# Down projection: more seven-product row pairs, and low halves of some weight units formed by accumulating Pool DMAs

A Trainium2 kernel in raw Bass, reviewed for correctness before it was run.

## The reference

~~~python
import jax, jax.numpy as jnp
from jax import lax
import numpy as np
D_MODEL = 2048
BATCH = 1
SEQ = 256
DEPTH = 1
D_POOL = D_MODEL // 2
POOL_WINDOWS = (2, 4, 8, 16)
POOL_GROUPS = len(POOL_WINDOWS)
POOL_GW = D_POOL // POOL_GROUPS
D_HGRN = D_MODEL // 2
HGRN_HEAD_DIM = 128
HGRN_HEADS = D_HGRN // HGRN_HEAD_DIM
CHUNK = 64
D_IN = D_POOL + 4 * D_HGRN + 2 * D_MODEL
D_FF = ((8 * D_MODEL // 3 + 127) // 128) * 128
CONV_WIDTH = 3
PLE_DIM = 256
EPS = 1e-6
kernel_name = "hybrid_pool_hgrn2_gated_block"
def rms_norm(x, w):
    xf = x.astype(jnp.float32)
    y = xf * lax.rsqrt(jnp.mean(xf * xf, axis=-1, keepdims=True) + EPS)
    return (y * w.astype(jnp.float32)).astype(x.dtype)
def multiscale_pool(u, w_mix, scale):
    B, S, _ = u.shape
    uf = u.astype(jnp.float32)
    cs0 = jnp.concatenate([jnp.zeros((B, 1, D_POOL), jnp.float32), jnp.cumsum(uf, axis=1)], axis=1)
    pos = jnp.arange(1, S + 1, dtype=jnp.float32)
    outs = []
    for g, w in enumerate(POOL_WINDOWS):
        c0 = cs0[..., g * POOL_GW:(g + 1) * POOL_GW]
        upper = c0[:, 1:]
        lower = jnp.concatenate([jnp.zeros((B, w - 1, POOL_GW), jnp.float32), c0[:, :S - w + 1]], axis=1)
        cnt = jnp.minimum(pos, float(w))[None, :, None]
        outs.append((upper - lower) / cnt)
    pooled = jnp.stack(outs, axis=2)
    d = (pooled - uf.reshape(B, S, POOL_GROUPS, POOL_GW)).astype(u.dtype)
    y = jnp.einsum('bsgc,gcd->bsgd', d, w_mix).reshape(B, S, D_POOL)
    return y * scale
def hgrn2(q, f_logit, inp, g, lb, norm_w):
    B, S, _ = q.shape
    H, Dh, C = HGRN_HEADS, HGRN_HEAD_DIM, CHUNK
    N = S // C
    f32 = jnp.float32
    lbf = lb.astype(f32)
    fl = f_logit.astype(f32)
    f = lbf + (1.0 - lbf) * jax.nn.sigmoid(fl)
    log_f = jnp.log(f)
    k = (1.0 - lbf) * jax.nn.sigmoid(-fl)
    def to_chunks(t):
        t = t.astype(f32).reshape(B, N, C, H, Dh)
        return jnp.transpose(t, (1, 0, 3, 2, 4))
    qc, kc, vc = to_chunks(q), to_chunks(k), to_chunks(inp)
    bc = jnp.cumsum(to_chunks(log_f), axis=-2)
    mask = jnp.tril(jnp.ones((C, C), dtype=bool))[:, :, None]
    def step(state, xs):
        q_, k_, v_, b_ = xs
        o_inter = jnp.einsum('bhtk,bhkv->bhtv', q_ * jnp.exp(b_), state)
        diff = b_[:, :, :, None, :] - b_[:, :, None, :, :]
        decay = jnp.exp(jnp.where(mask, diff, -jnp.inf))
        scores = jnp.einsum('bhtk,bhtsk,bhsk->bhts', q_, decay, k_)
        o = o_inter + jnp.einsum('bhts,bhsv->bhtv', scores, v_)
        b_last = b_[:, :, -1:, :]
        new_state = jnp.exp(b_last[:, :, 0, :])[..., None] * state + \
            jnp.einsum('bhsk,bhsv->bhkv', k_ * jnp.exp(b_last - b_), v_)
        return new_state, o
    state0 = jnp.zeros((B, H, Dh, Dh), f32)
    _, o = lax.scan(step, state0, (qc, kc, vc, bc))
    o = jnp.transpose(o, (1, 0, 3, 2, 4)).reshape(B, S, H, Dh)
    o = o * lax.rsqrt(jnp.mean(o * o, axis=-1, keepdims=True) + EPS)
    o = o * norm_w.astype(f32).reshape(H, Dh)
    o = o.reshape(B, S, D_HGRN) * jax.nn.silu(g.astype(f32))
    return o.astype(q.dtype)
def causal_depthwise_conv(z, w, b):
    S = z.shape[1]
    zp = jnp.pad(z, ((0, 0), (CONV_WIDTH - 1, 0), (0, 0)))
    y = b
    for j in range(CONV_WIDTH):
        y = y + w[j] * zp[:, j:j + S]
    return y
def setup_inputs(seed: int = 0) -> dict:
    key = jax.random.key(seed)
    ks = jax.random.split(key, 24)
    f32 = jnp.float32
    def nrm(k, shape, scale):
        return jax.random.normal(k, shape, f32) * scale
    L = DEPTH
    return {
        "x": nrm(ks[0], (BATCH, SEQ, D_MODEL), 1.0),
        "p": nrm(ks[1], (DEPTH, BATCH, SEQ, PLE_DIM), 1.0),
        "ln_mix_w": 1.0 + nrm(ks[2], (L, D_MODEL), 0.02),
        "w_in": nrm(ks[3], (L, D_MODEL, D_IN), D_MODEL ** -0.5),
        "pool_mix_w": nrm(ks[4], (L, POOL_GROUPS, POOL_GW, POOL_GW), POOL_GW ** -0.5),
        "pool_scale": 1.0 + nrm(ks[5], (L, D_POOL), 0.02),
        "hgrn_lb_logits": nrm(ks[6], (DEPTH + 1, D_HGRN), 0.1),
        "hgrn_norm_w": 1.0 + nrm(ks[7], (L, D_HGRN), 0.02),
        "w_branch_a": nrm(ks[8], (L, D_POOL, D_MODEL), D_POOL ** -0.5),
        "w_branch_b": nrm(ks[9], (L, D_HGRN, D_MODEL), D_HGRN ** -0.5),
        "w_out": nrm(ks[10], (L, D_MODEL, D_MODEL), D_MODEL ** -0.5),
        "ln_ffn_w": 1.0 + nrm(ks[11], (L, D_MODEL), 0.02),
        "w_up": nrm(ks[12], (L, D_MODEL, 2 * D_FF), D_MODEL ** -0.5),
        "conv_w": nrm(ks[13], (L, CONV_WIDTH, 2 * D_FF), CONV_WIDTH ** -0.5),
        "conv_b": nrm(ks[14], (L, 2 * D_FF), 0.01),
        "w_down": nrm(ks[15], (L, D_FF, D_MODEL), D_FF ** -0.5),
        "ln_ple_w": 1.0 + nrm(ks[16], (L, D_MODEL), 0.02),
        "w_ple_gate": nrm(ks[17], (L, D_MODEL, D_MODEL), D_MODEL ** -0.5),
        "w_ple": nrm(ks[18], (L, PLE_DIM, D_MODEL), PLE_DIM ** -0.5),
        "ln_final_w": 1.0 + nrm(ks[19], (D_MODEL,), 0.02),
    }
def reference(x, p, ln_mix_w, w_in, pool_mix_w, pool_scale, hgrn_lb_logits, hgrn_norm_w,
              w_branch_a, w_branch_b, w_out, ln_ffn_w, w_up, conv_w, conv_b, w_down,
              ln_ple_w, w_ple_gate, w_ple, ln_final_w):
    lb_all = jnp.cumsum(jax.nn.softmax(hgrn_lb_logits.astype(jnp.float32), axis=0), axis=0)
    split_idx = [D_POOL + j * D_HGRN for j in range(5)] + [D_POOL + 4 * D_HGRN + D_MODEL]
    for i in range(DEPTH):
        h = rms_norm(x, ln_mix_w[i])
        proj = h @ w_in[i]
        u_pool, q, f_logit, inp, g, gate_a, gate_b = jnp.split(proj, split_idx, axis=-1)
        y_a = multiscale_pool(u_pool, pool_mix_w[i], pool_scale[i]) @ w_branch_a[i]
        y_b = hgrn2(q, f_logit, inp, g, lb_all[i], hgrn_norm_w[i]) @ w_branch_b[i]
        merged = jax.nn.sigmoid(gate_a) * y_a + jax.nn.sigmoid(gate_b) * y_b
        x = x + merged @ w_out[i]
        h2 = rms_norm(x, ln_ffn_w[i])
        u = causal_depthwise_conv(h2 @ w_up[i], conv_w[i], conv_b[i])
        u_gate, u_val = jnp.split(u, 2, axis=-1)
        x = x + (jax.nn.silu(u_gate) * u_val) @ w_down[i]
        h3 = rms_norm(x, ln_ple_w[i])
        x = x + jax.nn.sigmoid(h3 @ w_ple_gate[i]) * (p[i] @ w_ple[i])
    return rms_norm(x, ln_final_w)
_drawn_inputs = setup_inputs
def setup_inputs(seed=0):
    import zlib
    import numpy as np
    out = dict(_drawn_inputs(seed))
    spreads = {}
    factors = {'ln_mix_w': 3.473,
     'pool_scale': 59.1,
     'hgrn_norm_w': 78.232,
     'ln_ffn_w': 14.316,
     'conv_b': 27.988,
     'ln_ple_w': 200.0,
     'ln_final_w': 24.504,
     'w_ple_gate': 22.832,
     'p': 8.0,
     'w_ple': 8.0}
    for name, (base, spread) in spreads.items():
        noise = np.random.default_rng([zlib.crc32(name.encode()), seed]).standard_normal(out[name].shape)
        drawn = base * np.exp(spread * noise) if base else spread * noise
        out[name] = __import__('jax').numpy.asarray(drawn.astype(out[name].dtype))
    for name, factor in factors.items():
        out[name] = (out[name] * factor).astype(out[name].dtype)
    return out
~~~

## The kernel before

This version passed the check below.

Parts that the change does not touch are left out, as marked.

~~~python
from contextlib import ExitStack
import concourse.bass as bass
import numpy as np
from concourse import mybir
ALU = mybir.AluOpType
ACT = mybir.ActivationFunctionType
AX_X = mybir.AxisListType.X
F32 = mybir.dt.float32
F32R = mybir.dt.float32r
I32 = mybir.dt.int32
P = 128
SEQ = 256
TB = SEQ // P
D = 2048
KD = D // P
D_POOL = 1024
D_HGRN = 1024
WINDOWS = (2, 4, 8, 16)
GW = D_POOL // len(WINDOWS)
HEADS = 8
CHUNK = 64
D_IN = D_POOL + 4 * D_HGRN + 2 * D
D_FF = ((8 * D // 3 + 127) // 128) * 128
KF = D_FF // P
PLE = 256
EPS = 1e-6
NCOL = 512
NQ = D // NCOL
FW = NCOL // 2
LAST_FW = D_FF % FW
HALVES = (64, 32, 16, 8, 4)
NEAR = HALVES[-1]
LAST = len(HALVES) + 1
STEPS = LAST + 1
LN_MIN = 2.0 ** -62
NEAR_MASK = len(HALVES) * P
RING = 4
LEAD = RING - 1
UK = KD // 2
UB = D_POOL // P // 2
UD = (KF + 1) // 2
NUP = (D_FF + FW - 1) // FW
MIX = 10 * UK
WOUT = MIX + NQ * 2 * (UK + UB)
UP = WOUT + NQ * UK
DOWN = UP + NUP * UK
GATE = DOWN + NQ * UD
UNITS = GATE + NQ * (UK + 1)
C_MIX = 10
C_WOUT = C_MIX + 4 * NQ
C_UP = C_WOUT + NQ
C_DOWN = C_UP + NUP
C_GATE = C_DOWN + NQ
COL_Q, COL_F, COL_I, COL_G = (D_POOL + j * D_HGRN for j in range(4))
COL_GA = D_POOL + 4 * D_HGRN
COL_GB = COL_GA + D
PROJ = [c + NCOL * g for g in range(2) for c in (COL_Q, COL_F, COL_I, COL_G)] + [0, NCOL]
END = [UK * (c + 1) for c in range(10)]
LEVEL0 = [END[4 * g + 1] + 5 + 2 * g for g in range(2)]
PV = [LEVEL0[g] + 26 for g in range(2)]
OBT = [PV[g] + 4 + 2 * g for g in range(2)]
# ... lines 62 to 67 left out
OUT_ORDER = ([(i, a) for a in range(2) for i in range(2)] + [(i, a) for i in range(2, UK - 2) for a in range(2)]
# ... lines 69 to 71 left out
def out_slot(n):
    return WOUT + 2 * UK * (n // 2) + 2 * UK - 2 + 2 * (n % 2)
X1_LAG = (2, 2, 1, 2)
def up_slot(j):
    return UP + UK * (j + 1)
def down_slot(n):
    return DOWN + 2 * UD * (n // 2) + 2 * UD - 1 + n % 2
def down_unit(p, i, a=0):
    return DOWN + 2 * UD * p + 2 * i + a
SEVEN_AT = ((5, 8, 11, 14, 17), (5, 8, 11, 14, 17))
GATES_AT = (1, 3, 5)
OUT_AT = ((2, 4), (3,))
N_GATES = len(GATES_AT) * (NQ - 1)
N_OUTS = sum(map(len, OUT_AT))
SEVENS = ([gate_unit(n, i) for n in range(1, NQ) for i in GATES_AT] + [out_unit(p, i) for p in range(2) for i in OUT_AT[p]]
          + [down_unit(p, i) for p in range(2) for i in SEVEN_AT[p]])
SEVEN = {u: q for q, u in enumerate(SEVENS)}
OUT_FORMS = [2, 4, 3]
DOWN_FORMS = len(GATES_AT) + len(OUT_FORMS)
FORM = ([f for n in range(1, NQ) for f in range(len(GATES_AT))] + [len(GATES_AT) + OUT_FORMS.index(i) for p in range(2) for i in OUT_AT[p]]
        + [DOWN_FORMS + q for q in range(len(SEVENS) - N_GATES - N_OUTS)])
N_FORMS = FORM[-1] + 1
SUMS_AT = {MIX + 2 * UK - 5 + 3 * f: f for f in range(len(GATES_AT))}
SUMS_AT.update((WOUT + at, len(GATES_AT) + f) for f, at in enumerate([-12, -9, 12]))
SUMS_AT.update((max(u - 4, DOWN + UK), FORM[q]) for u, q in SEVEN.items() if u >= DOWN)
FIRST_FORM_AT = min(s for s in SUMS_AT if s >= DOWN)
N_SEVEN = [N_GATES + N_OUTS + len(SEVEN_AT[0]), len(SEVENS)]
COMBINED_OUT = 4 * (NQ - 1)
COMBINED0 = COMBINED_OUT + 16
def gate_slot(n):
    return GATE + (UK + 1) * n + UK
def ple_slot(n):
    return gate_slot(n) + 1
def chunk_end(c):
    if c < C_MIX:
        return END[c]
    if c < C_WOUT:
        return merge_slot((c - C_MIX) // 4, (c - C_MIX) % 4)
    if c < C_UP:
# ... lines 111 to 116 left out
P_T = GATE + 4
X_TOK_AT = [gate_unit(NQ - 1, UK) + 2 * n + 4 for n in range(NQ)]
MIX_AT = [END[8] + 11, END[9] + 9]
PAD = max(WINDOWS)
SQ_AT = 6
MS_AT = SQ_AT + 4
STORE0 = MS_AT + 3
AUX_USES = sorted(
# ... lines 125 to 134 left out
AUX = {name: a for a, (_, name) in enumerate(AUX_USES)}
AUX_AT = {}
# ... lines 137 to 139 left out
VECS = [("ln_mix", KD), ("ln_ffn", KD), ("ln_ple", KD), ("pool_scale", 8), ("hgrn_norm", 8), ("lb", 16)]
VCOL = {}
# ... lines 142 to 145 left out
NVEC = _n
UP_PAIRS = (NUP - 2) // 2
X2_AT = {down_slot(n) + 2: n for n in range(NQ)}
MT_AT = {merge_slot(n, 3) + 2: n for n in range(NQ)}
GATES_COMBINE_AT = [gate_unit(n, GATES_AT[-1]) + 5 for n in range(NQ)]
OUT_COMBINE_AT = [out_unit(p, OUT_AT[p][-1]) + 5 for p in range(2)]
COMBINE_AT = [down_slot(2 * p) - 4 for p in range(2)]
SPLIT_TB = 3
def up_tile(j):
    return max(2 * j - 1, 0)
FILL = 312
def plus(base, per, it):
    return base if it is None else it * per + base
def build(nc, x, x_t, p_t, vecs, convs, w_in, pool_mix_w, w_branch_a, w_branch_b, w_out, w_up, w_down,
          w_ple_gate, w_ple, ln_final_w, ident_c, levels_c, counts_c, out):
    with ExitStack() as ctx:
        def sem(name):
            return ctx.enter_context(nc.semaphore(name))
        def sb(name, shape, dt=F32, where=ctx):
            return where.enter_context(nc.sbuf_tensor(name, shape, dt))
# ... lines 166 to 239 left out
        cv = sb("cv", [P, 4, SEQ], F32, up_tmp)
        act_sig = sb("act_sig", [P, 2, SEQ], F32, up_tmp)
        act = sb("act", [P, 2, SEQ], F32, up_tmp)
        rB = sb("rB", [P, SEQ], F32, up_tmp)
        up_tmp.close()
        w_sums = sb("w_sums", [P, 4, NCOL], F32, ffn)
        a_sums = sb("a_sums", [P, 2, SEQ], F32, ffn)
        a_sums_hi = sb("a_sums_hi", [P, 2, 4, P], F32R, ffn)
        a_sums_lo = sb("a_sums_lo", [P, 2, 4, P], F32R, ffn)
        ffn.close()
        w_sums_hi, w_sums_lo = (xT[:, KD // 2 + 4 * k:KD // 2 + 4 * (k + 1), :, :].rearrange("p k h t -> p (k h t)")
                                .rearrange("p (a n) -> p a n", n=NCOL) for k in range(2))
        last = ExitStack()
        lnf = sb("lnf", [P, D], F32, last)
        sig_g = sb("sig_g", [P, TB, NCOL], F32, last)
        p_raw = sb("p_raw", [P, 2, SEQ], F32, last)
        pT_hi = sb("pT_hi", [P, 2, SEQ], F32R, last)
        pT_lo = sb("pT_lo", [P, 2, SEQ], F32R, last)
        last.close()
        main = ctx.enter_context(nc.psum_tensor("main", [P, 2, TB, NCOL], F32))
        aux = ctx.enter_context(nc.psum_tensor("aux", [P, 2, 2 * NCOL], F32))
        raw_full = [sem(f"raw_full{r}") for r in range(RING)]
        hi_full = sem("hi_full")
        lo_full = sem("lo_full")
        units_done = sem("units_done")
        aux_ready = sem("aux_ready")
        x_in = [sem(f"x_in{i}") for i in range(UK)]
        raw_half = [sem(f"raw_half{r}") for r in range(RING)]
        junk_set, first_hi, hi_half, lo_half = map(sem, ("junk_set", "first_hi", "hi_half", "lo_half"))
        sq_part, sum_part = sem("sq_part"), sem("sum_part")
        const_in, vec_in, conv_in, tok_in, late_in, p_in, lnf_in, out_done = map(
            sem, ("const_in", "vec_in", "conv_in", "tok_in", "late_in", "p_in", "lnf_in", "out_done"))
        lb_ready, scan_keep_set, half_set = map(sem, ("lb_ready", "scan_keep_set", "half_set"))
        xT_hi_ready, xT_ready = map(sem, ("xT_hi_ready", "xT_ready"))
# ... lines 274 to 306 left out
            return w[0].rearrange("(k p) n -> p k n", p=P)
        w_in_v, w_a_v, w_b_v, w_out_v = map(row_tiles, (w_in, w_branch_a, w_branch_b, w_out))
        w_up_v, w_down_v, w_pg_v, w_ple_v = map(row_tiles, (w_up, w_down, w_ple_gate, w_ple))
        def aux_flat(name):
            return aux[:, AUX[name] % 2, :]
        def aux_blocks(name, n=4):
            return aux[:, AUX[name] % 2, 0:n * SEQ].rearrange("p (b t) -> p b t", t=SEQ)
        def aux_arrived(eng, name, it=None):
            eng.wait_ge(aux_ready, plus(AUX[name] + 1, 2, it))
        def chunk_done(eng, c, it=None):
            eng.wait_ge(units_done, plus(chunk_end(c), 2 * UK, it))
        def main_acc(c, tb, width=NCOL):
            if C_MIX <= c < C_WOUT and (c - C_MIX) % 4 >= 2:
                return aux[:, 1 - (c - C_MIX) % 2, tb * NCOL:tb * NCOL + width]
            return main[:, c % 2, tb, 0:width]
        def gate_product(k):
            return aux[:, 1 - k % 2, (k // 2) * NCOL:(k // 2 + 1) * NCOL]
        def m_blocks():
            return aux[:, 0, :].rearrange("p (b t) -> p b t", t=SEQ)
# ... lines 326 to 366 left out
        bT_flat = bT[:].rearrange("p h t -> p (h t)")
        kT_flat = kT[:].rearrange("p h t -> p (h t)")
        qT_flat = qT[:].rearrange("p h t -> p (h t)")
        o_heads = dec[:, 0, :].rearrange("p (b n) -> p b n", b=TB)
        block = ctx.enter_context(nc.Block())
        @block.sync
        def _(sp):
            def slot_split(u, it=None):
                if u >= RING:
                    sp.wait_ge(lo_full, plus(u - RING + 1, 2 * UK, it))
                if u - RING in SEVEN and it is None:
                    sp.wait_ge(w_summed, 2 * (SEVEN[u - RING] + 1))
            def rows(u, w, k, col):
                slot_split(u)
                n = min(2, w.shape[1] - k)
                sp.dma_start(raw[:, u % RING, 0:n, :], w[:, k:k + n, col:col + NCOL]).then_inc(raw_full[u % RING], 32)
            def up_unit(u, k, col, width, it=None):
                def src(c):
                    at = slice(c, c + width) if it is None else bass.ds(it * (2 * FW) + c, width)
                    return w_up_v[:, k:k + 2, at]
                slot_split(u, it)
                sp.dma_start(raw[:, u % RING, :, 0:width], src(col)).then_inc(raw_full[u % RING], 16)
                sp.dma_start(raw[:, u % RING, :, width:2 * width], src(D_FF + col)).then_inc(raw_full[u % RING], 16)
            x_v = x[0].rearrange("(b p) n -> p b n", p=P)
            def x_piece(i):
                at = slice(KD + 2 * i * SEQ if i else 0, KD + 2 * (i + 1) * SEQ)
                sp.dma_start(x_all[:, at], x_t[:, at]).then_inc(x_in[i], 16)
            def x_tok_piece(u):
                if u in X_TOK_AT:
                    n = X_TOK_AT.index(u)
                    sp.wait_ge(w_sums_done, 2 * N_GATES)
                    sp.dma_start(x_tok[:, :, cols(n)], x_v[:, :, cols(n)]).then_inc(tok_in, 16)
            def half_rows(u):
                slot_split(u)
                at = slice(PROJ[0], PROJ[0] + NCOL)
                if u:
                    sp.dma_start(raw[:, u % RING, 0, :], w_in_v[:, 2 * u, at]).then_inc(raw_half[u % RING], 16)
                sp.dma_start(raw[:, u % RING, 1, :], w_in_v[:, 2 * u + 1, at]).then_inc(raw_full[u % RING], 32)
            x_piece(0)
            for u in range(UK):
# ... lines 407 to 409 left out
            for u in range(UK, MIX):
                rows(u, w_in_v, 2 * (u % UK), PROJ[u // UK])
                if u == 14:
                    sp.dma_start(convT[:], convs).then_inc(conv_in, 16)
                    sp.dma_start(levels[:], levels_c).then_inc(late_in, 16)
                    sp.dma_start(counts[:], counts_c).then_inc(late_in, 16)
                    sp.dma_start(mixw[:].rearrange("p g a n -> p (g a) n"),
                                 pool_mix_w[0].rearrange("g (a p) n -> p (g a) n", p=P)).then_inc(late_in, 16)
# ... lines 418 to 462 left out
            send(0, slice(2 * NCOL, D))
            sp.wait_ge(y_low, 1)
            send(0, slice(0, 2 * NCOL))
            sp.wait_ge(y_high, 3)
            send(1, cols(2))
            sp.wait_ge(y_low, 2)
            send(1, cols(0))
            sp.wait_ge(y_high, 4)
            send(1, cols(3))
            sp.wait_ge(y_low, 3)
            send(1, cols(1))
            sp.wait_ge(out_done, 16 * 6)
        @block.tensor
        def _(pe):
# ... lines 477 to 524 left out
                th = hi[:, k + a, tb * P:(tb + 1) * P]
                tl = lo[:, k + a, tb * P:(tb + 1) * P]
                wh = w_hi[:, u % RING, a, 0:width]
                wl = w_lo[:, u % RING, a, 0:width]
                first, end = i == 0 and a == 0, i == n - 1 and a == tiles - 1
                pe.matmul(acc, th, wh, start=first, stop=False)
                pe.matmul(acc, th, wl, start=False, stop=False)
                return pe.matmul(acc, tl, wh, start=False, stop=end)
            def unit(u, c, i, n, hi, lo, k, it=None, width=NCOL, tiles=2):
                pe.wait_ge(lo_full, plus(u + 1, 2 * UK, it))
                for a in range(tiles):
                    for tb in range(TB):
                        mm = row_tile(u, c, i, n, hi, lo, k, a, tb, width, tiles)
                mm.then_inc(units_done, 1)
            def first_row_tile():
                wh, wl = w_hi[:, 0, 0, :], w_lo[:, 0, 0, :]
                th, tl = ([t[:, 0, tb * P:(tb + 1) * P] for tb in range(TB)] for t in (xT_hi, xT_lo))
                pe.wait_ge(xT_hi_ready, 1)
                pe.wait_ge(first_hi, 1)
# ... lines 544 to 551 left out
            def first_unit():
                first_row_tile()
                pe.wait_ge(xT_ready, 2)
                pe.wait_ge(lo_full, 1)
                for tb in range(TB):
                    mm = row_tile(0, 0, 0, UK, xT_hi, xT_lo, 0, 1, tb)
                mm.then_inc(units_done, 1)
            def chunk_unit(u, c, i, n, hi, lo, k, **more):
                if i == 0 and c >= 2:
# ... lines 561 to 575 left out
                pe.matmul(acc, th, wh, start=start, stop=False)
                pe.matmul(acc, th, wl, start=False, stop=False)
                return pe.matmul(acc, tl, wh, start=False, stop=stop)
            def act_block(k, tb):
                return aT_hi[:, k, tb * P:(tb + 1) * P], aT_lo[:, k, tb * P:(tb + 1) * P]
            def act_sum(q, k):
                hi, lo = form_parts(FORM[q])
                return hi[:, k, :], lo[:, k, :]
            def ring_tile(u, t):
                return w_hi[:, u % RING, t, :], w_lo[:, u % RING, t, :]
            def sum_tile(q, t):
                hi, lo = sums_parts(q)
                return hi[:, t, :], lo[:, t, :]
            def down_plain(u, p, i, a):
                pe.wait_ge(lo_full, u + 1)
                tiles = min(2, KF - 2 * i)
                for t in range(tiles):
                    for tb in range(TB):
                        mm = triple(down_acc(2 * p + a, tb), *act_block(2 * i + t, tb), *ring_tile(u, t),
                                    start=i == 0 and t == 0, stop=2 * i + t == KF - 1)
                mm.then_inc(units_done, 1)
            def down_seven(u, p, i, a):
                q = SEVEN[u - a]
                first, end = i == SEVEN_AT[p][0], i == SEVEN_AT[p][-1]
                pe.wait_ge(lo_full, u + 1)
                if a == 0:
                    if first:
                        if p:
                            pe.wait_ge(xT_ready, 4 * (2 * NQ + 2))
                        else:
                            pe.wait_ge(z_read, NUP + 1)
                    triple(product(p, 0), *act_block(2 * i, 0), *ring_tile(u, 0), start=first, stop=end)
                    mm = triple(down_acc(2 * p, 0), *act_block(2 * i + 1, 0), *ring_tile(u, 1), start=False, stop=False)
                else:
                    pe.wait_ge(a_sums_ready, FORM[q] + 1)
                    mm = triple(down_acc(2 * p + 1, 0), *act_sum(q, 2), *ring_tile(u, 1), start=False, stop=False)
                mm.then_inc(units_done, 1)
            def down_sums(u, p, i, half):
                q = SEVEN[u]
# ... lines 615 to 617 left out
                    triple(product(p, 1), *act_sum(q, 3), *sum_tile(q, 0), start=first, stop=end)
                    mm = triple(product(p, 3), *act_sum(q, 1), *sum_tile(q, 1), start=first, stop=end)
                else:
                    triple(product(p, 2), *act_sum(q, 0), *sum_tile(q, 2), start=first, stop=end)
                    mm = triple(down_acc(2 * p, 1), *act_block(2 * i + 1, 1), *sum_tile(q, 3), start=False, stop=False)
                mm.then_inc(w_sums_done, 1)
            def x_block_t(k, tb):
                return xT_hi[:, k, tb * P:(tb + 1) * P], xT_lo[:, k, tb * P:(tb + 1) * P]
            def gate_plain(u, i, a):
                pe.wait_ge(lo_full, u + 1)
                for t in range(2):
                    for tb in range(TB):
                        mm = triple(main[:, a, tb, :], *x_block_t(2 * i + t, tb), *ring_tile(u, t),
                                    start=i == 0 and t == 0, stop=i == UK - 1 and t == 1)
                mm.then_inc(units_done, 1)
            def gate_seven(u, n, i, a):
                q = SEVEN[u - a]
                first, end = i == GATES_AT[0], i == GATES_AT[-1]
                pe.wait_ge(lo_full, u + 1)
                if a == 0:
                    if first:
                        pe.wait_ge(gated, 4 * n)
                    triple(gate_product(0), *x_block_t(2 * i, 0), *ring_tile(u, 0), start=first, stop=end)
                    mm = triple(main[:, 0, 0, :], *x_block_t(2 * i + 1, 0), *ring_tile(u, 1), start=False, stop=False)
                else:
                    pe.wait_ge(a_sums_ready, FORM[q] + 1)
                    mm = triple(main[:, 1, 0, :], *act_sum(q, 2), *ring_tile(u, 1), start=False, stop=False)
                mm.then_inc(units_done, 1)
            def gate_weight_sums(u, n, i, half):
                q = SEVEN[u]
# ... lines 648 to 654 left out
                else:
                    triple(gate_product(2), *act_sum(q, 0), *sum_tile(q, 2), start=first, stop=end)
                    mm = triple(main[:, 0, 1, :], *x_block_t(2 * i + 1, 1), *sum_tile(q, 3), start=False, stop=False)
                mm.then_inc(w_sums_done, 1)
            def m_block_t(k, tb):
                return mT_hi[:, k, tb * P:(tb + 1) * P], mT_lo[:, k, tb * P:(tb + 1) * P]
            def out_seven(u, p, i, a):
                q = SEVEN[u - a]
                first, end = i == OUT_AT[p][0], i == OUT_AT[p][-1]
                pe.wait_ge(lo_full, u + 1)
                if a == 0:
                    if first:
                        if p:
                            pe.wait_ge(xT_ready, 4 * (NQ + 2))
                        else:
                            pe.wait_ge(gated, 4 * NQ)
                    triple(gate_product(0), *m_block_t(2 * i, 0), *ring_tile(u, 0), start=first, stop=end)
                    mm = triple(main[:, 0, 0, :], *m_block_t(2 * i + 1, 0), *ring_tile(u, 1), start=False, stop=False)
                else:
                    pe.wait_ge(a_sums_ready, FORM[q] + 1)
                    mm = triple(main[:, 1, 0, :], *act_sum(q, 2), *ring_tile(u, 1), start=False, stop=False)
                mm.then_inc(units_done, 1)
            def out_weight_sums(u, p, half):
                q, i = SEVEN[u], OUT_ORDER[(u - WOUT) % (2 * UK)][0]
# ... lines 679 to 687 left out
                    mm = triple(main[:, 0, 1, :], *m_block_t(2 * i + 1, 1), *sum_tile(q, 3), start=False, stop=False)
                mm.then_inc(w_sums_done, 1)
            def turn_x2(n):
                pe.wait_ge(x_new, 2 * (NQ + n + 1))
                for b in range(4):
                    for tb in range(TB):
                        mm = pe.transpose(x2_blocks(n)[:, b, tb * P:(tb + 1) * P], x_block(n)(b, tb), ident[:])
                mm.then_inc(x2_turned, 1)
            def up_rows(j, u, i, it=None, blocks=4):
                pe.wait_ge(lo_full, plus(u + 1, 2 * UK, it))
                if i == 0 and j:
                    pe.wait_ge(z_read, plus(j, 2, it))
                if i == 0 and j == 0:
                    pe.wait_ge(x_new, 2 * (NQ - 1))
                def long_rows():
                    for a in range(2):
                        k = 2 * i + a
                        for b in range(blocks):
                            mm = pe.matmul(up_acc(j, b), w_hi[:, u % RING, a, b * P:(b + 1) * P],
# ... lines 707 to 718 left out
                else:
                    long_rows()
                    mm = short_rows()
                mm.then_inc(units_done, 1)
            def token_sums():
                pe.wait_ge(sum_part, 5)
# ... lines 725 to 923 left out
                    u += 1
                if n == 0:
                    pe.wait_ge(pT_ready, 1)
                if n < NQ - 1:
                    chunk_unit(u, c + 1, 0, 1, pT_hi, pT_lo, 0)
                    u += 1
            c = C_GATE + 2 * (NQ - 1)
            for tb in range(TB):
                for j in range(SPLIT_TB):
                    pe.wait_ge(lo_full, u + j + 1)
                    for a in range(2):
                        i = UK - SPLIT_TB + j
                        mm = row_tile(u + j, c, i, UK, xT_hi, xT_lo, 2 * i, a, tb)
                mm.then_inc(gate_done, 1)
                if tb == 0:
                    main_released(c - 1)
                pe.wait_ge(lo_full, u + SPLIT_TB + 1)
                if tb == 0:
                    for a in range(2):
                        mm = row_tile(u + SPLIT_TB, c + 1, 0, 1, pT_hi, pT_lo, 0, a, tb)
                    mm.then_inc(ple_done, 1)
                    continue
                for b in range(2):
                    if b:
                        pe.wait_ge(emb_ready, 2 * (NQ - 1) + 1)
                    acc = last_ple(b)
# ... lines 950 to 953 left out
                        pe.matmul(acc, th, wl, start=False, stop=False)
                        mm = pe.matmul(acc, tl, wh, start=False, stop=a == 1)
                    mm.then_inc(ple_done, 1)
        @block.scalar
        def _(ac):
            def split_hi(u, it=None):
                if u >= UNITS:
                    return
                ac.wait_ge(raw_full[u % RING], plus(32 * (u // RING + 1), 32 * (2 * UK // RING), it))
                if u >= RING:
                    ac.wait_ge(units_done, plus(u - RING + 1, 2 * UK, it))
                w = width_of(u, it)
                if it is None and u - 1 in SEVEN:
                    ac.activation(w_hi[:, u % RING, 1, :], raw[:, u % RING, 1, :], ACT.Copy).then_inc(hi_full, 1)
                    return
                ac.activation(w_hi[:, u % RING, :, 0:w], raw[:, u % RING, :, 0:w], ACT.Copy).then_inc(hi_full, 1)
            def store(c, dst, norm, done, func=ACT.Copy):
                chunk_done(ac, c)
                ac.wait_ge(rstd_ready, norm + 1)
                for tb in range(TB):
                    ac.activation(dst(tb), main_acc(c, tb), func, scale=rstd[:, norm, tb:tb + 1]).then_inc(done, 1)
            def x_hi(i):
                ac.wait_ge(x_in[i], 16)
                for k in (2 * i, 2 * i + 1):
                    ac.activation(xT_hi[:, k, :], x_raw[:, k, :], ACT.Copy, scale=ln_mix[:, k:k + 1]).then_inc(xT_hi_ready, 1)
            def hi_blocks(name, dst, first, vec, done):
                if name[:3] == "x2T":
# ... lines 981 to 985 left out
                for b in range(4):
                    ac.activation(dst[:, first + b, :], src[:, b, :], ACT.Copy,
                                  scale=vecT[:, vec + b:vec + b + 1]).then_inc(done, 1)
            def half_hi(u):
                ac.wait_ge(raw_half[u % RING], 16 * (u // RING + 1))
                if u >= RING:
                    ac.wait_ge(units_done, u - RING + 1)
                ac.activation(w_hi[:, u % RING, 0, :], raw[:, u % RING, 0, :], ACT.Copy).then_inc(hi_half, 1)
                ac.wait_ge(raw_full[u % RING], 32 * (u // RING + 1))
                ac.activation(w_hi[:, u % RING, 1, :], raw[:, u % RING, 1, :], ACT.Copy).then_inc(hi_full, 1)
            def square_rows(q):
                ac.wait_ge(xT_ready, 4 * (q + 1))
# ... lines 998 to 1023 left out
            def hgrn(g, s):
# ... lines 1025 to 1029 left out
                if s == (STORE0 + 2, END[4] + 3)[g]:
                    aux_arrived(ac, f"qT{g}")
                    if g:
                        ac.wait_ge(qk_ready, STEPS)
                    ac.activation(qT[:], aux_blocks(f"qT{g}"), ACT.Copy).then_inc(qT_ready, 1)
                if s == END[c + 1]:
                    aux_arrived(ac, f"qT{g}")
# ... lines 1037 to 1116 left out
            def slot(s):
# ... lines 1118 to 1193 left out
                if s == P_T + 1:
                    ac.wait_ge(p_in, 16)
                    ac.activation(pT_hi[:], p_raw[:], ACT.Copy).then_inc(pT_hi_ready, 1)
            ac.dma_start(raw[:, 0, 0, :], w_in_v[:, 0, PROJ[0]:PROJ[0] + NCOL]).then_inc(raw_half[0], 16)
            ac.wait_ge(half_set, 1)
            ac.activation(warm[:], minus_half[:], ACT.Sigmoid)
            x_hi(0)
            ac.wait_ge(raw_full[0], 32)
            ac.activation(w_hi[:, 0, 1, :], raw[:, 0, 1, :], ACT.Copy).then_inc(hi_full, 1)
            for u in range(1, LEAD):
                half_hi(u)
# ... lines 1205 to 1217 left out
            def end_gate(tb):
# ... lines 1219 to 1221 left out
                ac.activation(sig_g[:, tb, :], main_acc(C_GATE + 2 * NQ - 2, tb), ACT.Sigmoid,
                              scale=rstd[:, 2, tb:tb + 1]).then_inc(sig_ready, 1)
            def end_square(tb, b, count):
                ac.wait_ge(x_new, 2 * (3 * NQ - 1) + count)
# ... lines 1226 to 1229 left out
                ac.activation(junk[:, 0:at.stop - at.start], x_tok[:, tb, at], ACT.Square,
                              accum_out=ssq_end[:, tb, b or 0:(b or 0) + 1]).then_inc(end_sq, 1)
            def end_scale(tb, at):
                ac.activation(x_tok[:, tb, at], x_tok[:, tb, at], ACT.Copy, scale=rstd[:, 3, tb:tb + 1]).then_inc(y_low, 1)
            end_gate(0)
            end_square(0, None, 1)
# ... lines 1236 to 1238 left out
            end_scale(0, slice(0, 2 * NCOL))
            end_square(1, 0, 2)
            end_square(1, 1, 3)
            ac.wait_ge(end_rstd, 2)
            end_scale(1, cols(0))
            end_scale(1, cols(1))
        @block.vector
        def _(dve):
            def split_lo(u, it=None):
                if u >= UNITS:
                    return
                dve.wait_ge(hi_full, plus(u + 1, 2 * UK, it))
                w = width_of(u, it)
                if it is None and u - 1 in SEVEN:
                    dve.tensor_tensor(w_lo[:, u % RING, 1, :], raw[:, u % RING, 1, :], w_hi[:, u % RING, 1, :].bitcast(F32),
                                      ALU.subtract).then_inc(lo_full, 1)
                    return
                dve.tensor_tensor(w_lo[:, u % RING, :, 0:w], raw[:, u % RING, :, 0:w], w_hi[:, u % RING, :, 0:w].bitcast(F32),
                                  ALU.subtract).then_inc(lo_full, 1)
            def half_lo(u):
                dve.wait_ge(hi_half, u)
                dve.tensor_tensor(w_lo[:, u % RING, 0, :], raw[:, u % RING, 0, :], w_hi[:, u % RING, 0, :].bitcast(F32),
                                  ALU.subtract).then_inc(lo_half, 1)
                dve.wait_ge(hi_full, u + 1)
                dve.tensor_tensor(w_lo[:, u % RING, 1, :], raw[:, u % RING, 1, :], w_hi[:, u % RING, 1, :].bitcast(F32),
                                  ALU.subtract).then_inc(lo_full, 1)
            def sum_rows(q):
                dve.wait_ge(sq_part, q + 1)
# ... lines 1267 to 1759 left out
            def end_scale(tb):
                xs = x_tok[:, tb, cols(NQ - 2)]
                dve.tensor_scalar(xs, xs, rstd[:, 3, tb:tb + 1], None, ALU.mult).then_inc(y_high, 1)
                xs = x_tok[:, tb, cols(NQ - 1)]
                dve.scalar_tensor_tensor(out=xs, in0=xs, scalar=rstd[:, 3, tb:tb + 1], in1=lnf[:, cols(NQ - 1)],
# ... lines 1765 to 1784 left out
        def _(pool):
            def power(base, dst, done):
                pool.tensor_tensor(dst, base, minus_half[:, 0:base.shape[1]], ALU.pow).then_inc(done, 1)
            def root(norm):
                pool.wait_ge(ms_ready, norm + 1)
                power(st[:, 1, :], st[:, 0, :], root_ready)
            pool.memset(minus_half[:], -0.5).then_inc(half_set, 1)
            for t in (uT[:, 0], uT[:, 1], wT[:]):
                pool.memset(t[:, :, 0:PAD], 0.0).then_inc(pad_set, 1)
            pool.memset(scan_keep[:], 1.0).then_inc(scan_keep_set, 1)
            pool.wait_ge(scan_keep_set, 1)
            pool.memset(scan_keep[:].rearrange("p (n m) -> p n m", m=CHUNK)[:, :, 0:1], 0.0).then_inc(scan_keep_set, 1)
            pool.wait_ge(half_set, 1)
            root(0)
            for g in range(2):
                if g:
                    pool.wait_ge(aux_ready, AUX["pv0"] + 1)
                pool.memset(scT[:], 0.0).then_inc(sc_zero, 1)
                for l in range(1, STEPS):
                    pool.wait_ge(dec_ready, STEPS * g + l + 1)
                    if l < LAST:
                        (keys, queries), k, q = keys_and_queries(l), first_and_second(kT, l), first_and_second(qT, l)
# ... lines 1807 to 1812 left out
                    else:
                        e = halves(dec[:, l % 2, :], P)
                        pool.tensor_tensor(e[:, :, 0, :], e[:, :, 0, :], halves(kT_flat, P)[:, :, 0, :], ALU.mult)
                        pool.tensor_tensor(e[:, :, 1, :], e[:, :, 1, :], halves(qT_flat, P)[:, :, 1, :], ALU.mult).then_inc(qk_ready, 1)
                pool.wait_ge(o_ms, g + 1)
                power(nrm[:, 1, :], nrm[:, 0, :], o_root)
                pool.wait_ge(g_ready, 2 * (g + 1))
                pool.tensor_tensor(dec[:, 0, :], dec[:, 0, :], g_tok[:].rearrange("p b n -> p (b n)"), ALU.mult).then_inc(o_gated, 1)
            def product(j, nf, it=None):
                pool.wait_ge(conv2, plus(j + 1, 1, it))
                pool.tensor_tensor(act[:, 0:nf, :], cv[:, 0:nf, :], cv[:, nf:2 * nf, :], ALU.mult).then_inc(prod_u, 1)
            root(1)
            product(0, 1)
            with pool.Fori(0, NUP - 1) as it:
                product(1, 2, it)
            root(2)
            for tb in range(TB):
                pool.wait_ge(end_ms, tb + 1)
                power(st[:, 1, tb:tb + 1], st[:, 0, tb:tb + 1], end_root)
_INS = ["w_in", "pool_mix_w", "w_branch_a", "w_branch_b", "w_out", "w_up", "w_down", "w_ple_gate", "w_ple", "ln_final_w"]
def laid_out(inputs):
    v = {n: np.asarray(inputs[n]) for n in ("x", "p", "ln_mix_w", "ln_ffn_w", "ln_ple_w", "pool_scale", "hgrn_norm_w",
                                            "hgrn_lb_logits", "conv_w", "conv_b")}
    rows = [v[n].reshape(-1, P) for n in ("ln_mix_w", "ln_ffn_w", "ln_ple_w", "pool_scale", "hgrn_norm_w", "hgrn_lb_logits")]
    conv = np.concatenate([v["conv_w"][0], v["conv_b"]], 0).reshape(4, 2 * KF, P)
# ... lines 1838 to 1845 left out
        same, left = s // (2 * m) == t // (2 * m), s % (2 * m) < m
        masks.append(np.concatenate([(same & left)[:, np.arange(P) % (2 * m) >= m], (same & ~left)[:, np.arange(P) % (2 * m) < m]], 1))
    masks += [(s // NEAR == t // NEAR) & (s <= t), (s // NEAR == t // NEAR) & (s >= t)]
    counts = [[w / min(t + 1, w) for t in range(PAD)] for w in WINDOWS]
    return (np.eye(P, dtype=np.float32), np.concatenate(masks, 1).astype(np.float32),
            np.broadcast_to(np.asarray(counts, np.float32), (P, 4, PAD)))
def kernel(**inputs):
    import concourse.bacc as bacc
    from concourse.bass_utils import run_bass_kernel_spmd
    nc = bacc.Bacc("TRN2", target_bir_lowering=False, num_devices=1)
    arrays, args = {}, []
    constants = dict(zip(("ident_c", "levels_c", "counts_c"), shape_constants()))
    for name, a in list(laid_out(inputs).items()) + [(n, inputs[n]) for n in _INS] + list(constants.items()):
        a = np.ascontiguousarray(a)
        arrays[f"in_{name}"] = a
        args.append(nc.dram_tensor(f"in_{name}", a.shape, mybir.dt.from_np(a.dtype), kind="ExternalInput").ap())
    out = nc.dram_tensor("out_0", (1, SEQ, D), F32, kind="ExternalOutput").ap()
    build(nc, *args, out)
    r = run_bass_kernel_spmd(nc, [arrays], core_ids=[0])
    return r.results[0]["out_0"]
~~~

## The change

The change takes work off TensorE and VectorE in the down projection. It raises the row pairs done with seven products from 5+5 to 6+7. For 19 plain units it stops using VectorE for the low half of the weights: ScalarE writes the negated rounded weights into a two-slot buffer `w_lo_more`, and an accumulating Pool DMA adds the original weights from DRAM, leaving `w - hi`. Half of the DMA scratch is given up to make room for that buffer.

~~~diff
--- before.py
+++ after.py
@@ -77,9 +77,9 @@
 def down_slot(n):
     return DOWN + 2 * UD * (n // 2) + 2 * UD - 1 + n % 2
 def down_unit(p, i, a=0):
     return DOWN + 2 * UD * p + 2 * i + a
-SEVEN_AT = ((5, 8, 11, 14, 17), (5, 8, 11, 14, 17))
+SEVEN_AT = ((5, 7, 10, 12, 15, 17), (3, 5, 8, 10, 12, 15, 17))
 GATES_AT = (1, 3, 5)
 OUT_AT = ((2, 4), (3,))
 N_GATES = len(GATES_AT) * (NQ - 1)
 N_OUTS = sum(map(len, OUT_AT))
@@ -97,8 +97,11 @@
 FIRST_FORM_AT = min(s for s in SUMS_AT if s >= DOWN)
 N_SEVEN = [N_GATES + N_OUTS + len(SEVEN_AT[0]), len(SEVENS)]
 COMBINED_OUT = 4 * (NQ - 1)
 COMBINED0 = COMBINED_OUT + 16
+LO_BY_DMA = [down_unit(p, i, 1) for p in range(2) for i in range(6 - 2 * p, 20) if i not in SEVEN_AT[p]]
+def lo_split(u):
+    return u + 1 - sum(v <= u for v in LO_BY_DMA)
 def gate_slot(n):
     return GATE + (UK + 1) * n + UK
 def ple_slot(n):
     return gate_slot(n) + 1
@@ -245,8 +248,9 @@
         w_sums = sb("w_sums", [P, 4, NCOL], F32, ffn)
         a_sums = sb("a_sums", [P, 2, SEQ], F32, ffn)
         a_sums_hi = sb("a_sums_hi", [P, 2, 4, P], F32R, ffn)
         a_sums_lo = sb("a_sums_lo", [P, 2, 4, P], F32R, ffn)
+        w_lo_more = sb("w_lo_more", [P, 2, 2, NCOL], F32R, ffn)
         ffn.close()
         w_sums_hi, w_sums_lo = (xT[:, KD // 2 + 4 * k:KD // 2 + 4 * (k + 1), :, :].rearrange("p k h t -> p (k h t)")
                                 .rearrange("p (a n) -> p a n", n=NCOL) for k in range(2))
         last = ExitStack()
@@ -260,8 +264,9 @@
         aux = ctx.enter_context(nc.psum_tensor("aux", [P, 2, 2 * NCOL], F32))
         raw_full = [sem(f"raw_full{r}") for r in range(RING)]
         hi_full = sem("hi_full")
         lo_full = sem("lo_full")
+        hi_negated, lo_added = sem("hi_negated"), [sem(f"lo_added{r}") for r in range(2)]
         units_done = sem("units_done")
         aux_ready = sem("aux_ready")
         x_in = [sem(f"x_in{i}") for i in range(UK)]
         raw_half = [sem(f"raw_half{r}") for r in range(RING)]
@@ -312,8 +317,15 @@
         def aux_blocks(name, n=4):
             return aux[:, AUX[name] % 2, 0:n * SEQ].rearrange("p (b t) -> p b t", t=SEQ)
         def aux_arrived(eng, name, it=None):
             eng.wait_ge(aux_ready, plus(AUX[name] + 1, 2, it))
+        def lo_arrived(eng, u, it=None):
+            if it is None and u in LO_BY_DMA:
+                k = LO_BY_DMA.index(u)
+                eng.wait_ge(hi_full, u + 1)
+                eng.wait_ge(lo_added[k % 2], 16 * (k // 2 + 1))
+            else:
+                eng.wait_ge(lo_full, plus(lo_split(u), 2 * UK, it))
         def chunk_done(eng, c, it=None):
             eng.wait_ge(units_done, plus(chunk_end(c), 2 * UK, it))
         def main_acc(c, tb, width=NCOL):
             if C_MIX <= c < C_WOUT and (c - C_MIX) % 4 >= 2:
@@ -372,9 +384,12 @@
         @block.sync
         def _(sp):
             def slot_split(u, it=None):
                 if u >= RING:
-                    sp.wait_ge(lo_full, plus(u - RING + 1, 2 * UK, it))
+                    if it is None and u - RING in LO_BY_DMA:
+                        sp.wait_ge(hi_full, u - RING + 1)
+                    else:
+                        lo_arrived(sp, u - RING, it)
                 if u - RING in SEVEN and it is None:
                     sp.wait_ge(w_summed, 2 * (SEVEN[u - RING] + 1))
             def rows(u, w, k, col):
                 slot_split(u)
@@ -530,9 +545,9 @@
                 pe.matmul(acc, th, wh, start=first, stop=False)
                 pe.matmul(acc, th, wl, start=False, stop=False)
                 return pe.matmul(acc, tl, wh, start=False, stop=end)
             def unit(u, c, i, n, hi, lo, k, it=None, width=NCOL, tiles=2):
-                pe.wait_ge(lo_full, plus(u + 1, 2 * UK, it))
+                lo_arrived(pe, u, it)
                 for a in range(tiles):
                     for tb in range(TB):
                         mm = row_tile(u, c, i, n, hi, lo, k, a, tb, width, tiles)
                 mm.then_inc(units_done, 1)
@@ -581,14 +596,15 @@
             def act_sum(q, k):
                 hi, lo = form_parts(FORM[q])
                 return hi[:, k, :], lo[:, k, :]
             def ring_tile(u, t):
-                return w_hi[:, u % RING, t, :], w_lo[:, u % RING, t, :]
+                low = w_lo_more[:, LO_BY_DMA.index(u) % 2, t, :] if u in LO_BY_DMA else w_lo[:, u % RING, t, :]
+                return w_hi[:, u % RING, t, :], low
             def sum_tile(q, t):
                 hi, lo = sums_parts(q)
                 return hi[:, t, :], lo[:, t, :]
             def down_plain(u, p, i, a):
-                pe.wait_ge(lo_full, u + 1)
+                lo_arrived(pe, u)
                 tiles = min(2, KF - 2 * i)
                 for t in range(tiles):
                     for tb in range(TB):
                         mm = triple(down_acc(2 * p + a, tb), *act_block(2 * i + t, tb), *ring_tile(u, t),
@@ -596,9 +612,9 @@
                 mm.then_inc(units_done, 1)
             def down_seven(u, p, i, a):
                 q = SEVEN[u - a]
                 first, end = i == SEVEN_AT[p][0], i == SEVEN_AT[p][-1]
-                pe.wait_ge(lo_full, u + 1)
+                lo_arrived(pe, u)
                 if a == 0:
                     if first:
                         if p:
                             pe.wait_ge(xT_ready, 4 * (2 * NQ + 2))
@@ -623,18 +639,18 @@
                 mm.then_inc(w_sums_done, 1)
             def x_block_t(k, tb):
                 return xT_hi[:, k, tb * P:(tb + 1) * P], xT_lo[:, k, tb * P:(tb + 1) * P]
             def gate_plain(u, i, a):
-                pe.wait_ge(lo_full, u + 1)
+                lo_arrived(pe, u)
                 for t in range(2):
                     for tb in range(TB):
                         mm = triple(main[:, a, tb, :], *x_block_t(2 * i + t, tb), *ring_tile(u, t),
                                     start=i == 0 and t == 0, stop=i == UK - 1 and t == 1)
                 mm.then_inc(units_done, 1)
             def gate_seven(u, n, i, a):
                 q = SEVEN[u - a]
                 first, end = i == GATES_AT[0], i == GATES_AT[-1]
-                pe.wait_ge(lo_full, u + 1)
+                lo_arrived(pe, u)
                 if a == 0:
                     if first:
                         pe.wait_ge(gated, 4 * n)
                     triple(gate_product(0), *x_block_t(2 * i, 0), *ring_tile(u, 0), start=first, stop=end)
@@ -660,9 +676,9 @@
                 return mT_hi[:, k, tb * P:(tb + 1) * P], mT_lo[:, k, tb * P:(tb + 1) * P]
             def out_seven(u, p, i, a):
                 q = SEVEN[u - a]
                 first, end = i == OUT_AT[p][0], i == OUT_AT[p][-1]
-                pe.wait_ge(lo_full, u + 1)
+                lo_arrived(pe, u)
                 if a == 0:
                     if first:
                         if p:
                             pe.wait_ge(xT_ready, 4 * (NQ + 2))
@@ -693,9 +709,9 @@
                     for tb in range(TB):
                         mm = pe.transpose(x2_blocks(n)[:, b, tb * P:(tb + 1) * P], x_block(n)(b, tb), ident[:])
                 mm.then_inc(x2_turned, 1)
             def up_rows(j, u, i, it=None, blocks=4):
-                pe.wait_ge(lo_full, plus(u + 1, 2 * UK, it))
+                lo_arrived(pe, u, it)
                 if i == 0 and j:
                     pe.wait_ge(z_read, plus(j, 2, it))
                 if i == 0 and j == 0:
                     pe.wait_ge(x_new, 2 * (NQ - 1))
@@ -929,16 +945,16 @@
                     u += 1
             c = C_GATE + 2 * (NQ - 1)
             for tb in range(TB):
                 for j in range(SPLIT_TB):
-                    pe.wait_ge(lo_full, u + j + 1)
+                    lo_arrived(pe, u + j)
                     for a in range(2):
                         i = UK - SPLIT_TB + j
                         mm = row_tile(u + j, c, i, UK, xT_hi, xT_lo, 2 * i, a, tb)
                 mm.then_inc(gate_done, 1)
                 if tb == 0:
                     main_released(c - 1)
-                pe.wait_ge(lo_full, u + SPLIT_TB + 1)
+                lo_arrived(pe, u + SPLIT_TB)
                 if tb == 0:
                     for a in range(2):
                         mm = row_tile(u + SPLIT_TB, c + 1, 0, 1, pT_hi, pT_lo, 0, a, tb)
                     mm.then_inc(ple_done, 1)
@@ -959,8 +975,13 @@
             def split_hi(u, it=None):
                 if u >= UNITS:
                     return
                 ac.wait_ge(raw_full[u % RING], plus(32 * (u // RING + 1), 32 * (2 * UK // RING), it))
+                if it is None and u in LO_BY_DMA:
+                    k = LO_BY_DMA.index(u)
+                    if k > 1:
+                        ac.wait_ge(units_done, LO_BY_DMA[k - 2] + 1)
+                    ac.activation(w_lo_more[:, k % 2], raw[:, u % RING], ACT.Copy, scale=-1.0).then_inc(hi_negated, 1)
                 if u >= RING:
                     ac.wait_ge(units_done, plus(u - RING + 1, 2 * UK, it))
                 w = width_of(u, it)
                 if it is None and u - 1 in SEVEN:
@@ -1244,9 +1265,9 @@
             end_scale(1, cols(1))
         @block.vector
         def _(dve):
             def split_lo(u, it=None):
-                if u >= UNITS:
+                if u >= UNITS or (it is None and u in LO_BY_DMA):
                     return
                 dve.wait_ge(hi_full, plus(u + 1, 2 * UK, it))
                 w = width_of(u, it)
                 if it is None and u - 1 in SEVEN:
@@ -1824,8 +1845,13 @@
             root(1)
             product(0, 1)
             with pool.Fori(0, NUP - 1) as it:
                 product(1, 2, it)
+            for k, u in enumerate(LO_BY_DMA):
+                p, i = divmod((u - DOWN) // 2, UD)
+                pool.wait_ge(hi_negated, k + 1)
+                pool.dma_start(w_lo_more[:, k % 2], w_down_v[:, 2 * i:2 * i + 2, (2 * p + 1) * NCOL:(2 * p + 2) * NCOL],
+                               accum_op=ALU.add).then_inc(lo_added[k % 2], 16)
             root(2)
             for tb in range(TB):
                 pool.wait_ge(end_ms, tb + 1)
                 power(st[:, 1, tb:tb + 1], st[:, 0, tb:tb + 1], end_root)
@@ -1851,9 +1877,9 @@
             np.broadcast_to(np.asarray(counts, np.float32), (P, 4, PAD)))
 def kernel(**inputs):
     import concourse.bacc as bacc
     from concourse.bass_utils import run_bass_kernel_spmd
-    nc = bacc.Bacc("TRN2", target_bir_lowering=False, num_devices=1)
+    nc = bacc.Bacc("TRN2", target_bir_lowering=False, num_devices=1, dynamic_dma_scratch_size=8192)
     arrays, args = {}, []
     constants = dict(zip(("ident_c", "levels_c", "counts_c"), shape_constants()))
     for name, a in list(laid_out(inputs).items()) + [(n, inputs[n]) for n in _INS] + list(constants.items()):
         a = np.ascontiguousarray(a)
~~~

## The check

The check is the build for the chip, then a run in the instruction-level simulator with its race detector on. The run must end, and the outputs must be finite and agree with the reference within bounds. The ways it can end:

A. it passes
B. a data race: two accesses to the same memory (SBUF, PSUM or DRAM) that nothing orders, a PSUM bank conflict among them
C. a semaphore race: a wait that different increments can meet, or an increment or clear that is not ordered with a wait and can change what the wait sees
D. deadlock or hang: instructions wait on each other for ever, whether the build finds the cycle, the simulator stops, or the run times out
E. NaN or inf turns up in an output or on the way
F. wrong values: finite, but they differ from the reference by more than the check allows
G. a read of memory that was never written or still holds another tile's data, or an access out of bounds
H. the build refuses the kernel: no space, an operand or instruction that the hardware rules do not allow, or a check of the builder such as low-precision accumulation
I. the chip stops the program with an error

## The review, before the run

Constants: DOWN=384, GATE=472, UNITS=508, UD=22. `LO_BY_DMA` is 397, 401, 403, 407, 411, 413, 417, 421, 423 and then 437, 441, 443, 447, 451, 455, 457, 461, 465, 467. That is 19 units, all with a=1, none in a seven pair, and all with two row tiles (i ≤ 19).

**`lo_full` counts.** VectorE now skips 19 increments. `lo_split(u)` subtracts exactly the skipped units ≤ u, so waits on other units stay exact, and gate units wait for u+1-19. Loop waits use bases below 397 and are unchanged. Every visible wait with u ≥ 397 goes through `lo_arrived`. A leftover `lo_full, u + 1` in omitted code would hang, but none is visible.

**`w_lo_more`.** The chain is ScalarE write, `hi_negated`, Pool DMA, `lo_added[k % 2]`, PE read, `units_done`, next ScalarE write. The rewrite waits for `LO_BY_DMA[k - 2] + 1`. Units two apart in the list differ by at least 6, so this wait is weaker than the ordinary `u - RING + 1` and cannot add a cycle. DMA k+2 cannot be issued before PE has consumed k, so no two DMAs in flight share a semaphore. The waits of 16*(k//2+1) are exact.

**`raw` and `w_hi`.** For these units SP waits for `hi_full`. ScalarE issues the negated copy before the high copy, so both reads of `raw` precede that increment. PE waits for `hi_full` directly. A later `w_lo` write still follows `hi_full`, and hence PE's release of the slot.

**Pool order.** The DMAs follow the last `product` and precede `root(2)`. That root needs x2 complete, after unit 471, so Pool does not block the chain.

**DMA contents.** `divmod((u - DOWN) // 2, UD)` returns (p, i), and columns `(2p+1)*NCOL` match a=1. Rounding is symmetric in sign, so -hi + w is the residual, which needs few bits. The destination is F32R, which the Trainium skill's DMA page counts as a cast; casts and accumulates are both allowed on the Pool queue. A builder refusal of the two together, or rounding of the source before the add, is a remaining risk.

**Space.** The buffer takes 2·2·512·4 = 8192 bytes per partition. Halving a 16 KiB scratch returns the same amount. One DMA has 256 runs of 2 KiB, about 16 per engine, which fits the smaller ring. At `ffn`'s end the buffer sits 18 KiB past `up_tmp`'s base, behind `w_sums` and the `a_sums` tensors. Its first write, for unit 397, comes after the first form at slot 392, so old `up_tmp` readers should be finished.

**Earlier start in the second pair.** Unit 434 waits for `xT_ready` 40, so x2T quarters 0 and 1 must be split before ScalarE needs unit 434 done for `split_hi(438)`. x2 quarter 1 is made at slot 430. Quarter 2 is made at 473 and, if the gate takes rows in order, is needed by unit 476, a lag of 3. The same lag gives 433. The output projection also allows four slots, 194 to 198.

**Tighter seven spacing.** Pairs are now four units apart in places. The gates already run at that spacing with i=1, 3, 5, so the weight-sum buffers cope. The activation sums have two slots, presumably alternating by form. Most reuses come six units after the older pair starts, but i=8, 10, 12 of the second pair (444, 448, 452) reuse a slot at 448, only four after 444. VectorE or ScalarE would then wait for PE's sums of 444. The splits for units through about 450 and the weight sums should already have been issued, so PE can finish. This deserves the least trust, because the slot order and the reuse wait are in omitted code.

**Counts and numerics.** `N_SEVEN` becomes 18 and 25, and `FORM` extends to 19 forms. The last pair stays at i=17, so the combine slots 423 and 467 still follow it by five. Two more pairs per output half at most add little rounding.

Chances: A 0.68, B 0.06, C 0.02, D 0.09, E 0.01, F 0.05, G 0.02, H 0.06, I 0.01.

Forecast: A

## The result

The version passed the check. It also gave the right result on a Trainium2 chip.

## An earlier try

An earlier version of this change failed with a data race:

~~~text
RaceCondition: Single-core race (core 0)
READ(w_hi) without proper synchronization with prior op WRITE(w_hi) which is Activation instruction #742, but this READ is only synchronized with Activation instructions through #741.
Prior Instruction I-7744 : ACT Activation wait:S[units_done]>=394 out=[dt.float32r@w_hi_set+1024:[[4096, 128], [1, 1024]]] in=[dt.float32@raw_set+1024:[[4096, 128], [1, 1024]], 0, 1, 0] func=ActivationFunctionType.Copy  update:S[hi_full]++1
Current Instruction I-4880 :  PE Matmult wait:S[lo_added0]>=16 out=[dt.float32@main_set+1024:[[2048, 128], [1, 512]]] in=[dt.float32r@w_hi_set+1024:[[4096, 128], [1, 512]], dt.float32r@aT_hi_set+3072:[[11008, 128], [1, 128]]] start_tensor_calc=False stop_tensor_calc=False tile_size=(128, 128) tile_position=(0, 0) 
~~~

From that version to this one:

~~~diff
--- before.py
+++ after.py
@@ -315,18 +315,19 @@
         def aux_flat(name):
             return aux[:, AUX[name] % 2, :]
         def aux_blocks(name, n=4):
             return aux[:, AUX[name] % 2, 0:n * SEQ].rearrange("p (b t) -> p b t", t=SEQ)
         def aux_arrived(eng, name, it=None):
             eng.wait_ge(aux_ready, plus(AUX[name] + 1, 2, it))
         def lo_arrived(eng, u, it=None):
             if it is None and u in LO_BY_DMA:
                 k = LO_BY_DMA.index(u)
+                eng.wait_ge(hi_full, u + 1)
                 eng.wait_ge(lo_added[k % 2], 16 * (k // 2 + 1))
             else:
                 eng.wait_ge(lo_full, plus(lo_split(u), 2 * UK, it))
         def chunk_done(eng, c, it=None):
             eng.wait_ge(units_done, plus(chunk_end(c), 2 * UK, it))
         def main_acc(c, tb, width=NCOL):
             if C_MIX <= c < C_WOUT and (c - C_MIX) % 4 >= 2:
                 return aux[:, 1 - (c - C_MIX) % 2, tb * NCOL:tb * NCOL + width]
             return main[:, c % 2, tb, 0:width]
~~~

## Which parts matter

Each of these was run through the same check:

- the change without its part at lines 534 to 600 (from `pe.wait_ge(lo_full, plus(u + 1, 2 * UK, it))`) of the kernel before: failed with a data race ("RaceCondition: Single-core race (core 0) / WRITE(w_lo_more) without proper synchronization with prior op WRITE(w_lo_more) that updates lo_added0 to 16, but this WRITE only waited on lo_added0 >= 0. The prior op is SDMA packets on SWDGE queue 0 (qPoolDynamic) engines 0,1,2,3,4,5,6,7,8,9,10,11,12,13,14,15 (#0 on engine 0). / Prior Instruction I-10544 :  PL DMACopy wait:S[hi_negated]>=1 out=[dt.float32r@w_lo_more_set:[[2048, 128], [512, 2], [1, 512]]] in=[dt.float32@in_w_down_set+3146240:[[2048, 128], [262144, 2], [1, 512]]] queue=qPoolDynamic mode=Copy oob")
- the change without its part at lines 963 to 1855 (from `if u >= RING:`) of the kernel before: was refused by the build ("AssertionError: ran out of SBUF while allocating tensor w_lo_more (dt.float32r[128, 2, 2, 512]); need 8192B, have 2016B (base=227328, top=229344) /   line 1879, in kernel: build(nc, *args, out) /   line 252, in build: w_lo_more = sb("w_lo_more", [P, 2, 2, NCOL], F32R, ffn)")

## Why

The new path for a low half has five steps: negated copy, accumulating DMA, PE read, `units_done`, next negated copy. Each hand-over from one engine or queue to the next has its own wait.

**`w_hi` of a DMA unit.** ScalarE writes `w_lo_more` first and increments `hi_negated`. Only then does it write `w_hi` and increment `hi_full`. Pool starts the DMA after `hi_negated` alone, so `lo_added` says nothing about `w_hi`. The line that covers it is `eng.wait_ge(hi_full, u + 1)` in `lo_arrived`.

The earlier try lacked only that line and raced. Its ScalarE write waits for `units_done` 394, which is u - 4 + 1 for u = 397, the first entry of `LO_BY_DMA`. The PE read waits only for `lo_added0` at 16 and uses `aT_hi` at 3072 = 12·256, which is row block 12 of pair i = 6. On the old path one wait covered both halves, because VectorE waited for `hi_full` before it raised `lo_full`.

**`w_lo_more` used again.** Slot k % 2 is rewritten after `ac.wait_ge(units_done, LO_BY_DMA[k - 2] + 1)`. That protects the slot from DMA k - 2 only because PE waited for `lo_added` before counting the unit.

With the part at lines 534 to 600 left out, `down_plain` waits on `lo_full` again and `ring_tile` reads `w_lo`. The race detector then reported an unordered second write to `w_lo_more`. The earlier write there is the DMA with `hi_negated` ≥ 1, so k = 0 and unit 397. The report as printed does not identify the later write.

The same chain keeps one DMA in flight per `lo_added` semaphore, so each multiple of 16 belongs to one transfer.

**`lo_full` counts.** VectorE skips 19 units, and `lo_split` subtracts the skipped ones up to u. Unit 398 waits for 398, which is what VectorE reaches after skipping 397. A wait left at `u + 1` would ask for later units, and once four or more skips have built up, the four-slot ring should stop. Not run by itself.

**`raw`.** For these units SP waits for `hi_full`. ScalarE issues both reads of `raw` before that increment, and VectorE no longer reads the slot. Had the high copy come first, `hi_full` would not have covered the negated read. Not run.

**Space.** The buffer needs 8192 bytes per partition. With the part at lines 963 to 1855 left out, which holds `dynamic_dma_scratch_size=8192`, the build had 2016. The smaller scratch therefore has to free at least 6176 bytes, and the pass shows that it does. The smaller scratch was also enough for these 19 DMAs.

**Numerics.** `scale=-1.0` on the same raw weights gives -hi, and the DMA adds w from the matching rows and columns. The left-out run prints the source offset 3146240 = 12·128·2048 + 512, the rows of i = 6 and column block 1. The output passed, so any rounding at the float32r destination stays within the check.

The evidence does not single out the new `SEVEN_AT`. Reuse of the sums and the earlier start at i = 3 depend partly on omitted lines. The pass covers them, but no run varies them.

## On a chip

The version also gave the right result on a Trainium2 chip, so the pass does not stand alone. The Trainium skill's page "DMA: Bandwidth & Descriptors" says that an accumulating DMA reads its destination and writes it later with nothing holding the bytes, so on a chip the path depends on the waits around `w_lo_more` in the code. How much room the waits for the tighter seven-product spacing leave is not shown.

## The review in hindsight

The forecast was right. The deciding step was to treat `w_hi` apart from the low half: "PE waits for `hi_full` directly", together with the note that ScalarE issues the negated copy first. The earlier try failed for want of exactly that wait.

The chain given for `w_lo_more`, with one DMA in flight per semaphore, was also right. The run without the part at lines 534 to 600, PE's new waits for these units among it, broke at that reuse.

On space, the review matched 8192 bytes against half of a 16 KiB scratch. The refused build shows 2016 bytes already free, so the balance was a little easier than that. The conclusion holds.

The place it trusted least, the reuse of activation sums at units 444 to 452, gave no trouble in the passing run. No run isolates it, and the slot alternation it presumed lies in omitted lines, so its caution there was fair.

## What to carry to other kernels

When a value moves from one producer chain to another, list everything the old wait implied. Here `lo_full` also covered the high half, and `lo_added` did not, which was the race in the earlier try. When a slot's reuse is guarded by the consumer's done count, check that the consumer itself waited for the DMA that fills the slot. When a producer skips some increments, lower each later wait on that semaphore by the number skipped up to the unit it waits for, and give the skipped units a wait of their own.
